# A change to a kernel

A Trainium2 kernel in Tile. Each change is traced through the code before it is run; then its result is given, and at the end why.

## The inputs

From the reference program:

~~~python
D_MODEL = 1024
BATCH = 1
SEQ = 256
DEPTH = 2
N_A = DEPTH // 2
N_B = DEPTH - N_A
D_FF = 2816
LRU_WIDTH = D_MODEL
LRU_BLOCKS = 4
LRU_BW = LRU_WIDTH // LRU_BLOCKS
CONV_W = 4
LRU_C = 8.0
N_HEADS = 16
HEAD_DIM = 64
D_ATTN = N_HEADS * HEAD_DIM
Q_BLOCK = 128
EPS = 1e-6
GRID_W = 64
CTX_LEN = 256
FOUR_GROUPS = 4
FOUR_GC = D_MODEL // 8
FOUR_WIDTH = FOUR_GROUPS * FOUR_GC
NA_HEADS = 8
NA_HEAD_DIM = D_MODEL // 16
NA_WIDTH = NA_HEADS * NA_HEAD_DIM
NA_WIN_ROWS = 8
NA_WIN_COLS = 16
POOL_SIZES = (2, 4, 8, 16)
POOL_GC = D_MODEL // len(POOL_SIZES)
MLP_HIDDEN = 4 * D_MODEL
N_MOD = 6
RMS_EPS = 1e-6
N_EVEN = (DEPTH + 1) // 2
N_ODD = DEPTH // 2
_drawn_inputs = setup_inputs
def setup_inputs(seed=0):
    out = dict(first_inputs(seed))
    for name, value in second_inputs(seed + 1).items():
        if name != "x":
            out[name + "_2"] = value
    return out
def setup_inputs(seed=0):
    import zlib
    import numpy as np
    out = dict(_drawn_inputs(seed))
    spreads = {}
    factors = {'ffn1_norm': 8.0,
     'mix_norm': 4.568,
     'a_b_r': 8.0,
     'a_b_i': 8.0,
     'kv_norm': 5.112,
     'k_norm': 8.0,
     'q_norm': 8.0,
     'ffn2_norm': 8.0,
     'norm1_g_2': 7.466,
     'norm2_g_2': 14.7,
     'q_norm_g_2': 24.853,
     'k_norm_g_2': 8.0,
     'rpb_2': 64.0,
     'pool_scale_2': 28.168}
    for name, (base, spread) in spreads.items():
        noise = np.random.default_rng([zlib.crc32(name.encode()), seed]).standard_normal(out[name].shape)
        drawn = base * np.exp(spread * noise) if base else spread * noise
        out[name] = __import__('jax').numpy.asarray(drawn.astype(out[name].dtype))
    for name, factor in factors.items():
        out[name] = (out[name] * factor).astype(out[name].dtype)
    return out
~~~

## The kernel

This version passes the check below. Parts that the changes do not touch are left out, as marked.

~~~python
from contextlib import ExitStack
import numpy as np
import concourse.bass as bass
import concourse.tile as tile
from concourse import mybir
F32 = mybir.dt.float32
F32R = mybir.dt.float32r
AF = mybir.ActivationFunctionType
ALU = mybir.AluOpType
AX = mybir.AxisListType
P = 128
S = 256
D = 1024
DFF = 2816
HID = 4096
EPS = 1e-6
BIG = 1e30
FLUSH_AT = 4
FLUSH_T = 6
TAIL = 1
AHEAD = 600
ACT, ACC = 32, 1
LS, LN = (2, 4), (3, 6)
PIN_E, PIN_M = -1, -2
PIECE = 1024
TAGS, BUFS = {k: 't' for k in ('sq', 'n', 'mn', 'mv', 'q', 'gs', 'mr', 'on', 'y', 'rp', 's', 'p', 'pT','st','sg','wT')}, {'t': 6}
STEPS = ((2, 1), (3, 1))
TICKS = (0, 3)
ODD = 3
WARM, SETUP = 15, 2
EVEN_LOAD, EVEN_PART, EVEN_F = (6, 8, 10, 12), (14, 15, 16, 17), (0, 2, 5, 6, 7, 8)
STICK_LOAD, STICK_PART, STICK_Q = (9, 13), (15, 16, 16, 16), (None, 3)
PIN1 = lambda s, l: s.gains[2]
STICK_N = ((0, 0), (5, 5))
def _chunks(n):
    out = []
    c = 0
    while c < n:
        w = min(512, n - c)
        out.append((c, w))
        c += w
    return out
def _groups(rows, w):
    kt, per = rows // P, 2048 // w
    return [(k, min(per, kt - k)) for k in range(0, kt, per)]
def _pack_tile(w, k0, nk, c0, wd):
    return w[k0 * P : (k0 + nk) * P, c0 : c0 + wd].reshape(nk, P, wd).transpose(1, 0, 2).reshape(P, nk * wd)
def _plan(rows, cols):
    off, plan = 0, []
    for c0, wd in _chunks(cols):
        parts = []
        for k0, nk in _groups(rows, wd):
            parts.append((k0, nk, off))
            off += P * nk * wd
        plan.append((c0, wd, parts))
    return plan, off
def _pack(w):
    plan, total = _plan(*w.shape)
    out = np.empty(total, w.dtype)
    for c0, wd, parts in plan:
        for k0, nk, off in parts:
            out[off : off + P * nk * wd] = _pack_tile(w, k0, nk, c0, wd).reshape(-1)
    return out
def _col(v):
    return np.asarray(v).reshape(-1, P).T
def _turned(x):
    return np.ascontiguousarray(x.T.reshape(4, 2, P, S).transpose(0, 2, 1, 3).reshape(4 * P, 2 * S))
_WEIGHTS = {}
for _l in range(2):
    _WEIGHTS[f"f1a{_l}"] = ("ffn1_w13", _l, D, 2 * DFF)
    _WEIGHTS[f"f1b{_l}"] = ("ffn1_w2", _l, DFF, D)
    _WEIGHTS[f"f2a{_l}"] = ("ffn2_w13", _l, D, 2 * DFF)
    _WEIGHTS[f"f2b{_l}"] = ("ffn2_w2", _l, DFF, D)
    _WEIGHTS[f"m1{_l}"] = ("w_mlp1_2", _l, D, HID)
    _WEIGHTS[f"m2{_l}"] = ("w_mlp2_2", _l, HID, D)
_WEIGHTS["win"] = ("a_w_in", 0, D, 2 * D)
_WEIGHTS["wout"] = ("a_w_out", 0, D, D)
_WEIGHTS["kv"] = ("w_kv", None, D, 2 * D)
_WEIGHTS["wq"] = ("b_w_q", 0, D, D)
_WEIGHTS["wo"] = ("b_w_o", 0, D, D)
_WEIGHTS["wie"] = ("w_in_even_2", 0, D, 2 * D)
_WEIGHTS["woe"] = ("w_out_even_2", 0, D, D)
_VECS = {}
def _vec_table():
    names = []
    for l in range(2):
        names += [(f"ffn1_norm{l}", 8), (f"mix_norm{l}", 8), (f"ffn2_norm{l}", 8), (f"norm1{l}", 8), (f"norm2{l}", 8)]
        names += [(f"b_mod{l}", 48)]
    names += [("kv_norm", 8), ("conv_w", 32), ("conv_b", 8), ("b_r", 8), ("b_i", 8), ("lam", 8)]
    names += [("pool_scale", 8), ("k_norm", 1), ("q_norm", 1), ("k_norm2", 1), ("q_norm2", 1)]
    off = 0
    for n, w in names:
        _VECS[n] = (off, w)
        off += w
    return off
_NV = _vec_table()
def _layout(inputs):
    g = {k: np.asarray(v) for k, v in inputs.items()}
    a = {}
    a["x"] = _turned(g["x"][0])
    a["ctx"] = _turned(g["ctx_2"][0])
    for name, (src, l, _, _) in _WEIGHTS.items():
        w = g[src] if l is None else g[src][l]
        a[name] = np.concatenate([_pack(w[:, :DFF]), _pack(w[:, DFF:])]) if w.shape[1] == 2 * DFF else _pack(w)
    for l in range(2):
        a[f"mod{l}"] = np.ascontiguousarray(g["w_mod_2"][l].T.reshape(24, 2, P, D).transpose(0, 2, 1, 3)).reshape(-1)
    a["c"] = np.concatenate([g["c_2"][0], g["c_ctx_2"]])
    vec = np.zeros((P, _NV), np.float32)
    def put(name, cols):
        o, w = _VECS[name]
        vec[:, o : o + w] = cols
    for l in range(2):
        put(f"ffn1_norm{l}", _col(g["ffn1_norm"][l]))
        put(f"mix_norm{l}", _col(g["mix_norm"][l]))
        put(f"ffn2_norm{l}", _col(g["ffn2_norm"][l]))
        put(f"norm1{l}", _col(g["norm1_g_2"][l]))
        put(f"norm2{l}", _col(g["norm2_g_2"][l]))
        put(f"b_mod{l}", _col(g["b_mod_2"][l]))
    put("kv_norm", _col(g["kv_norm"]))
    put("conv_w", np.concatenate([_col(g["a_conv_w"][0][k]) for k in range(4)], axis=1))
    put("conv_b", _col(g["a_conv_b"][0]))
    put("b_r", _col(g["a_b_r"][0]))
    put("b_i", _col(g["a_b_i"][0]))
    put("lam", _col(g["a_lambda"][0]))
    put("pool_scale", _col(g["pool_scale_2"][0]))
    for name, src in (("k_norm", "k_norm"), ("q_norm", "q_norm"), ("k_norm2", "k_norm_g_2"), ("q_norm2", "q_norm_g_2")):
        v = g[src].reshape(-1)
        put(name, np.concatenate([v, v]).reshape(P, 1))
    a["vec"] = vec
    for name, src in (("wr", "a_w_r"), ("wi", "a_w_i")):
        a[name] = np.ascontiguousarray(g[src][0].reshape(4, 2, P, 256).transpose(2, 0, 1, 3).reshape(P, 2048))
    a["wpool"] = np.ascontiguousarray(g["w_pool_2"][0].reshape(4, 2, P, 256).transpose(2, 0, 1, 3).reshape(P, 2048))
    rpb = g["rpb_2"][0]
    q = np.arange(64)
    start = np.clip(q - 8, 0, 48)
    k = np.arange(64)
    inside = (k[None, :] >= start[:, None]) & (k[None, :] < start[:, None] + 16)
    dc = np.clip(k[None, :] - q[:, None] + 15, 0, 30)
    bias = np.empty((2, 64, 8, 6, 64), np.float32)
    for rp in range(2):
        for s in range(6):
            bias[rp, :, :, s, :] = np.where(inside[:, None, :], rpb[:, 5 + s - rp, :][:, dc].transpose(1, 0, 2), -BIG)
    bias = bias.reshape(P, 2, 4, 384)
    a["rpb"] = np.concatenate([bias[:, :, :2], np.zeros((P, 2, 1, 384), np.float32), bias[:, :, 2:]], axis=2).reshape(P, 2 * 5 * 384)
    i = np.arange(P)
    ident = np.eye(P, dtype=np.float32)
    flip = ident[::-1]
    hidden = np.where(i[:, None] + i[None, :] <= 127, -BIG, 0.0)
    n = np.arange(S)
    ang = 2.0 * np.pi * (np.outer(n, n) % S) / S
    fn = np.concatenate([np.cos(ang), np.sin(ang)], axis=1) / np.sqrt(S * P)
    fn = fn.reshape(2, P, 2 * S).transpose(1, 0, 2).reshape(P, 4 * S)
    angc = 2.0 * np.pi * (np.outer(i, i) % P) / P
    fc = np.concatenate([np.cos(angc), -np.sin(angc)], axis=1)
    pool = np.zeros((4, S, S))
    for gi, w in enumerate((2, 4, 8, 16)):
        lo, hi = np.clip(n - w // 2, 0, S), np.clip(n + w - w // 2, 0, S)
        for t in range(S):
            pool[gi, lo[t] : hi[t], t] = 1.0 / (hi[t] - lo[t])
            pool[gi, t, t] -= 1.0
    pool = pool.reshape(4, 2, P, S).transpose(2, 0, 1, 3).reshape(P, 8 * S)
    a["con"] = np.concatenate([ident, flip, hidden], axis=1).astype(np.float32)
    a["dft"] = np.concatenate([fn.astype(np.float32), g["w_four_2"][0].transpose(1, 0, 2).reshape(P, 512), fc.astype(np.float32)], axis=1)
    a["pool"] = pool.astype(np.float32)
    return a
def v2(t):
    return t.rearrange("p (b n) -> p b n", b=2)
class _Kernel:
    def __init__(self, ctx, tc, dram, out, stop=None):
        self.tc, self.nc, self.dram, self.out, self.stop = tc, tc.nc, dram, out, stop
        pool = lambda name, bufs, **k: ctx.enter_context(tc.tile_pool(name=name, bufs=bufs, **k))
        self.const = pool("const", 1)
        self.raw_p = pool("raw", 4)
        self.hi_p = pool("hi", 4)
        self.lo_p = pool("lo", 4)
        self.act_p = pool("act", ACT)
        self.acc_p = pool("acc", ACC)
        self.junk_p = pool("junk", 1)
        self.sm_p = pool("sm", 6)
        self.ps = pool("ps", 6, space=bass.MemoryType.PSUM)
        self.pt = pool("pt", 2, space=bass.MemoryType.PSUM)
        self.background = []
        self.deferred = []
        self.marks = []
        self.steps = []
        self.early = {}
        self.gains = {}
    def vec(self, name, k=0, n=None):
        o, w = _VECS[name]
        return self.vecs[:, o + k : o + (w if n is None else k + n)]
    def slot(self, name, dtype=F32, shape=(P, 512)):
        tag = TAGS.get(name, "a")
        return self.act_p.tile(list(shape), dtype, tag=tag, name=name, bufs=BUFS.get(tag, ACT))
    def pair(self):
        return self.slot("ah", F32R), self.slot("al", F32R)
    def behind(self, ins):
        return self.tc.issue_after(ins.ins)
    def ahead(self):
        return self.tc.high_priority(AHEAD)
    def next_chunk(self, name, i):
        return self.chunk(name, i, self.marks[-2:-1])
    def bank(self, name="mm"):
        return self.ps.tile([P, 512], F32, tag="mm", name=name)
    def tbank(self, name="tr"):
        return self.pt.tile([P, 512], F32, tag="tr", name=name)
    def split(self, src, hi, lo, engine=None):
        nc = self.nc
        nc.scalar.activation(out=hi, in_=src, func=AF.Copy)
        (engine or nc.vector).tensor_tensor(out=lo, in0=src, in1=hi.bitcast(F32), op=ALU.subtract)
    def raw_tile(self):
        return self.raw_p.tile([P, 2048], F32, tag="raw", name="raw")
    def raw(self, name, off, n):
        if (name, off) in self.early:
            return self.early.pop((name, off))
        t = self.raw_tile()
        self.nc.sync.dma_start(t[:, :n], self.dram[name][off : off + P * n].rearrange("(p n) -> p n", p=P))
        return t
    def wsplit(self, t, n, small):
        hi = self.hi_p.tile([P, 2048], F32R, tag="hi", name="hi")
        lo = self.lo_p.tile([P, 2048], F32R, tag="lo", name="lo")
        piece = 512 if small else PIECE
        for i in range(0, n, piece):
            sl = slice(i, min(n, i + piece))
            self.split(t[:, sl], hi[:, sl], lo[:, sl])
        return hi, lo
    def parts(self, name, parts, wd, pins=(), rider=None):
        out = []
        for k0, nk, off in parts:
# ... lines 229 to 234 left out
            for j in range(nk):
                sl = slice(j * wd, (j + 1) * wd)
                out.append((k0 + j, hi[:, sl], lo[:, sl]))
                if rider is not None:
                    rider(k0 + j, raw[:, sl])
        return out
    def chunk(self, name, i, pins=(), rider=None):
        _, rows, cols = _WEIGHTS[name][1:]
        plan, _ = _plan(rows, cols)
        _, wd, parts = plan[i]
        return wd, self.parts(name, parts, wd, pins, rider)
    def shifted_chunk(self, name, i, sh):
        acc = self.acc_p.tile([P, 512], F32, tag="acc", name="acc")
        def rider(k, w):
            with self.ahead():
                self.scaled_sum(acc, w, sh[:, k : k + 1], k == 0)
        return self.chunk(name, i, rider=rider), acc
    def scaled_sum(self, acc, w, s, first):
        if first:
            self.nc.vector.tensor_scalar(out=acc, in0=w, scalar1=s, scalar2=None, op0=ALU.mult)
        else:
            self.nc.vector.scalar_tensor_tensor(out=acc, in0=w, scalar=s, in1=acc, op0=ALU.mult, op1=ALU.add)
    def chunk_ff(self, name, part, c, pins=()):
        base = part * P * (D // P) * DFF
        c0, wd = _chunks(DFF)[c]
        parts = [(k0, nk, base + P * (D // P) * c0 + P * k0 * wd) for k0, nk in _groups(D, wd)]
        return wd, self.parts(name, parts, wd, pins)
    def mm_token(self, ps, a, t, w, first, last, lo=None):
        nc = self.nc
        k, wh, wl = w
        ah, al = a[k // 2]
        o = (k % 2) * S + t * P
        ah, al = ah[:, o : o + P], al[:, o : o + P]
        if lo != 1:
            nc.tensor.matmul(ps, lhsT=ah, rhs=wh, start=first, stop=False)
            nc.tensor.matmul(ps, lhsT=ah, rhs=wl, start=False, stop=False)
        if lo != 0:
            nc.tensor.matmul(ps, lhsT=al, rhs=wh, start=False, stop=last)
# ... lines 273 to 286 left out
    def defer(self, fn):
        self.deferred.append(fn)
    def flush(self, n=None):
        todo, self.deferred = self.deferred[:n], self.deferred[len(self.deferred[:n]):]
        for fn in todo:
            fn()
    def stages(self, n, *fns, fill=None):
        fill = fill or {}
        for i in range(n + max(lag for _, lag in fns)):
            if i:
                self.flush()
            for fn, lag in reversed(fns):
                if 0 <= i - lag < n:
                    fn(i - lag)
            for fn in fill.get(i, ()):
                fn()
    def unit(self, a, t, chunk, name="mm"):
        wd, ws = chunk
        ps = self.bank(name)
        n = len(self.deferred)
        for i, w in enumerate(ws):
            if i == min(FLUSH_AT, len(ws) - 1):
                self.flush(n)
            self.mm_token(ps[:, :wd], a, t, w, i == 0, i == len(ws) - 1)
        return ps
    def lead_units(self, a, chunk, name="mm"):
        wd, ws = chunk
        ps = [self.bank(name), self.bank(name)]
        with ExitStack() as stack:
            for k2 in range(len(ws) // 2):
                if k2 == 2:
                    self.flush()
                for t in range(2):
                    if (k2, t) in STEPS:
# ... lines 321 to 326 left out
    def turned(self, a, chunk, done, name="mm", lead=False):
        wd, ws = chunk
        nb = wd // S
        if lead:
            banks = [self.bank(name) for _ in range(nb)]
            with ExitStack() as stack:
                for k2 in range(len(ws) // 2):
                    if k2 >= 2:
                        self.flush()
                    for j in range(nb):
                        if (k2, j) in STEPS:
# ... lines 338 to 346 left out
        for j in range(nb):
            ps = self.bank(name)
            for b in range(2):
                n = len(self.deferred)
                for i, w in enumerate(ws):
                    if i == FLUSH_T:
                        self.flush(n)
                    self.mm_turned(ps, a, 2 * j + b, w, i == 0, i == len(ws) - 1)
            done(j, ps)
    def transpose4(self, src, n=4):
        ps = self.tbank()
        for j in range(n):
            self.nc.tensor.transpose(ps[:, j * P : (j + 1) * P], src[:, j * P : (j + 1) * P], self.ident)
        return ps
    def split_tr(self, src, dst, half, t):
        ps = self.transpose4(src)
        for j in range(2):
            if t == 0:
                dst[2 * half + j] = self.pair()
            tr = ps[:, j * S : (j + 1) * S].rearrange("p (b n) -> p b n", b=2)
            hi, lo = (v2(z)[:, :, t * P : (t + 1) * P] for z in dst[2 * half + j])
            self.split(tr, hi, lo)
    def squares(self, k2, src):
        sq = self.slot("sq")
        self.nc.scalar.activation(out=sq, in_=src, func=AF.Square)
        if k2 == 0:
            self.acc_sq = sq
        else:
            self.nc.gpsimd.tensor_tensor(out=self.acc_sq, in0=self.acc_sq, in1=sq, op=ALU.add)
    def fold(self, sq):
        self.nc.gpsimd.tensor_tensor(out=sq[:, 0:S], in0=sq[:, 0:S], in1=sq[:, S : 2 * S], op=ALU.add)
        return sq[:, 0:S]
    def rstd(self, parts, want, tag="rs"):
# ... lines 380 to 386 left out
        ms = self.sm_p.tile([P, 2], F32, tag="ms", name="ms")
        rs = self.sm_p.tile([P, 2], F32, tag=tag, name="rs")
        nc.vector.tensor_scalar(out=ms, in0=ps[:, 0:2], scalar1=1.0 / D, scalar2=EPS, op0=ALU.mult, op1=ALU.add)
        nc.gpsimd.tensor_tensor(out=rs, in0=ms, in1=self.mhalf[:, 0:2], op=ALU.pow)
        if not want:
            return rs, None
        diag = self.slot("diag")
# ... lines 394 to 398 left out
    def spread(self, diag):
        ps = self.tbank()
        self.norm_mm = self.nc.tensor.matmul(ps[:, 0:S], lhsT=self.ones, rhs=diag[:, 0:S], start=True, stop=True)
        return ps[:, 0:S]
    def later_norm(self, parts, want, done, soon=False):
        def one():
            rs, diag = self.rstd(parts, want)
            if not want:
                done(rs, None)
                return
            def two():
                r = self.slot("R")
                ps = self.spread(diag)
                if soon:
                    done(rs, r[:, 0:S], ps)
                    return
                self.nc.scalar.activation(out=r[:, 0:S], in_=ps, func=AF.Copy)
                done(rs, r[:, 0:S])
            (self.steps.append if soon else self.defer)(two)
        (self.steps.append if soon else self.defer)(one)
    def step(self, stack):
        if self.steps:
            self.steps.pop(0)()
            stack.enter_context(self.behind(self.norm_mm))
# ... lines 423 to 435 left out
    def set_norm(self, rs, r):
        self.rs, self.R = rs, r
    def prep(self, gain, k2, xT, want=True):
        xT[k2] = self.gained(self.x[k2], k2, self.vec(gain))
        self.squares(k2, self.x[k2])
        if k2 == 3:
            self.later_norm([self.fold(self.acc_sq)], want, self.set_norm)
    def load(self):
        nc = self.nc
        con = self.const.tile([P, 3 * P], F32, name="con")
        self.x = [self.const.tile([P, 512], F32, name=f"x{k}") for k in range(4)]
        self.vecs = self.const.tile([P, _NV], F32, name="vecs")
        self.ones = self.const.tile([P, P], F32, name="ones")
        nc.gpsimd.memset(self.ones, 1.0)
        self.mhalf = self.const.tile([P, 16], F32, name="mhalf")
        nc.gpsimd.memset(self.mhalf, -0.5)
        warm = self.tbank()
        for _ in range(WARM):
            nc.tensor.matmul(warm[:, 0:P], lhsT=self.ones, rhs=self.ones, start=True, stop=True)
        nc.sync.dma_start(self.vecs, self.dram["vec"])
        first = [self.raw_tile() for _ in range(2)]
        for k in range(4):
            nc.sync.dma_start(self.x[k], self.dram["x"][k * P : (k + 1) * P])
            src = self.dram["f1a0"][(k // 2) * P * 2048 : (k // 2 + 1) * P * 2048].rearrange("(p n) -> p n", p=P)
            for i in range(2):
                sl = slice((k % 2) * 1024 + i * 512, (k % 2) * 1024 + (i + 1) * 512)
                nc.sync.dma_start(first[k // 2][:, sl], src[:, sl])
        for i in range(2):
            self.early["f1a0", i * P * 2048] = first[i]
        self.con = con
        self.ident = con[:, 0:P]
        self.flip = con[:, P : 2 * P]
        self.hidden = con[:, 2 * P : 3 * P]
    def tick(self):
        if self.background:
            self.background.pop(0)()
    def residual(self, k2, ps, scale):
        nc = self.nc
        x = self.x[k2]
        if isinstance(scale, float):
            nc.vector.scalar_tensor_tensor(out=x, in0=ps, scalar=scale, in1=x, op0=ALU.mult, op1=ALU.add)
            return
        for b in range(2):
            sl = slice(b * S, (b + 1) * S)
            nc.vector.scalar_tensor_tensor(
                out=x[:, sl], in0=ps[:, sl], scalar=scale[:, 2 * k2 + b : 2 * k2 + b + 1], in1=x[:, sl], op0=ALU.mult, op1=ALU.add
            )
    def by_token(self, out, ps, op=ALU.mult):
        self.nc.vector.tensor_tensor(out=v2(out), in0=v2(ps), in1=self.R.unsqueeze(1).to_broadcast([P, 2, S]), op=op)
    def ffn(self, a_name, b_name, xT, after, before=None, inject=None, first=False):
# ... lines 486 to 488 left out
        def gate_done(c, j, ps):
            s = s_[j] = self.slot("gs")
            self.by_token(s, ps)
            nc.scalar.activation(out=s, in_=s, func=AF.Silu)
            nc.gpsimd.tensor_tensor(out=v2(s), in0=v2(s), in1=self.R.unsqueeze(1).to_broadcast([P, 2, S]), op=ALU.mult)
        def up_done(c, j, ps):
            s = s_.pop(j)
            nc.vector.tensor_tensor(out=s, in0=ps, in1=s, op=ALU.mult)
            hi, lo = hT[2 * c + j] = self.pair()
            self.split(s, hi, lo)
        for c in range(nch):
# ... lines 500 to 506 left out
            self.turned(xT, gate, lambda j, ps: gate_done(c, j, ps), "g", lead=c == 0)
            if c == 0 and before is not None:
                before()
            up = self.chunk_ff(a_name, 1, c)
            self.turned(xT, up, lambda j, ps: up_done(c, j, ps), "u")
            if (c in TICKS and not first) or (c >= 3 and first):
                self.tick()
            if c == 0 and inject is not None:
                self.flush()
                inject()
        self.gemm2(b_name, hT, 0.5, after)
    def gemm2(self, name, aT, scale, after):
# ... lines 519 to 525 left out
        for h in range(2):
            _, wd, parts = plan[h]
            banks, tiles = [None, None], {}
            for i, j in order:
                n = len(self.deferred)
                if i == 0:
                    banks[j] = self.bank("o")
                if i not in tiles:
                    tiles[i] = self.parts(name, parts[i : i + 1], wd, marks[h : h + 1] if np_ <= 2 else ())
                for b in range(2):
# ... lines 536 to 539 left out
                step += 1
                self.flush(n)
                if i == np_ - 1:
                    self.residual(2 * h + j, banks[j], scale)
                    after(2 * h + j)
    def gemm2_parts(self, name, aT, scale, after):
        _, rows, cols = _WEIGHTS[name][1:]
        plan, _ = _plan(rows, cols)
        tiles = {}
        def load(h, i, pins=()):
            _, wd, parts = plan[h]
            tiles[h, i] = self.parts(name, parts[i : i + 1], wd, pins)
        def part(h, i, j):
            n = len(self.deferred)
            ps = self.bank("o")
            if (h, i) not in tiles:
                load(h, i)
            ws = tiles[h, i]
            for b in range(2):
                for w in ws:
                    self.mm_turned(ps, aT, 2 * j + b, w, w is ws[0], w is ws[-1])
            self.flush(n)
            self.residual(2 * h + j, ps, scale)
            if i == len(plan[h][2]) - 1:
                after(2 * h + j)
        return load, part
    def decay_rate(self):
        nc = self.nc
        t = lambda n: self.const.tile([P, 8], F32, name=n)
# ... lines 569 to 587 left out
    def const_raw(self, name, n, width):
        per = 2048 // width
        out = []
        for i in range(0, n, per):
            m = min(per, n - i)
            t = self.raw_p.tile([P, 2048], F32, tag="raw", name=name)
            self.nc.sync.dma_start(t[:, : m * width], self.dram[name][:, i * width : (i + m) * width])
            out += [t[:, j * width : (j + 1) * width] for j in range(m)]
        return out
    def rglru(self, xT, after):
# ... lines 598 to 615 left out
            self.marks.append(mark)
        for c in range(2):
            self.turned(xT, self.chunk("win", 2 + c), lambda j, ps: rec_done(c, j, ps), lead=c == 0)
        wr, wi = self.const_raw("wr", 4, 512), self.const_raw("wi", 4, 512)
        tt, ii, e0 = [], [], []
        def gate_done(c, j, ps):
            self.by_token(gT[2 * c + j], ps)
        def gates(b):
            tt.append(self.slot("tt")), ii.append(self.slot("ii"))
            for w, bias, dst in ((wr, "b_r", tt[b]), (wi, "b_i", ii[b])):
                ps = self.bank()
                for d in range(2):
                    for c in range(2):
                        nc.tensor.matmul(
                            ps[:, d * S : (d + 1) * S], lhsT=w[b][:, c * 256 + d * P : c * 256 + (d + 1) * P],
                            rhs=xc[b][:, c * S : (c + 1) * S], start=c == 0, stop=c == 1,
                        )
                for d in range(2):
                    self.last = nc.scalar.activation(
                        out=dst[:, d * S : (d + 1) * S], in_=ps[:, d * S : (d + 1) * S], func=AF.Sigmoid, bias=self.vec(bias, 2 * b + d, 1)
                    )
            nc.gpsimd.tensor_tensor(out=ii[b], in0=ii[b], in1=xc[b], op=ALU.mult)
        self.turned(xT, self.chunk("win", 0), lambda j, ps: gate_done(0, j, ps))
        for b in range(4):
            gates(b)
            if b == 0:
                self.decay_rate()
        for b in range(4):
            e0.append(self.slot("e0"))
            for d in range(2):
                f, sl = 2 * b + d, slice(d * S, (d + 1) * S)
                with self.behind(self.last):
                    nc.scalar.activation(out=e0[b][:, sl], in_=tt[b][:, sl], func=AF.Exp, scale=self.rate8[:, f : f + 1])
                    i2 = nc.scalar.activation(out=tt[b][:, sl], in_=tt[b][:, sl], func=AF.Tanh, scale=self.rate4[:, f : f + 1])
            nc.vector.tensor_scalar(out=e0[b], in0=e0[b], scalar1=1.0, scalar2=None, op0=ALU.add)
            p = self.slot("rp")
            nc.vector.scalar_tensor_tensor(out=p, in0=tt[b], scalar=1.0, in1=e0[b], op0=ALU.add, op1=ALU.mult)
            nc.vector.scalar_tensor_tensor(out=e0[b], in0=p, scalar=-4.0, in1=e0[b], op0=ALU.add, op1=ALU.mult)
        with self.behind(i2):
            for b in range(4):
                i3 = nc.scalar.activation(out=tt[b], in_=tt[b], func=AF.Sqrt)
        for b in range(4):
            nc.vector.scalar_tensor_tensor(out=tt[b], in0=e0[b], scalar=-0.5, in1=tt[b], op0=ALU.mult, op1=ALU.mult)
            nc.vector.tensor_scalar(out=e0[b], in0=e0[b], scalar1=-0.5, scalar2=-1.0, op0=ALU.mult, op1=ALU.add)
            nc.gpsimd.tensor_tensor(out=ii[b], in0=ii[b], in1=tt[b], op=ALU.mult)
            for d in range(2):
                sl = slice(d * S, (d + 1) * S)
                nc.vector.tensor_tensor_scan(
                    out=rec[b][:, sl], data0=e0[b][:, sl], data1=ii[b][:, sl], initial=0.0, op0=ALU.mult, op1=ALU.add
                )
        self.turned(xT, self.chunk("win", 1), lambda j, ps: gate_done(1, j, ps))
        aT = [None] * 4
        def gated():
            self.flush()
            with self.behind(i3):
                for b in range(4):
                    nc.scalar.activation(out=gT[b], in_=gT[b], func=AF.Gelu_apprx_tanh)
            for b in range(4):
                y = self.slot("y")
                nc.gpsimd.tensor_tensor(out=y, in0=gT[b], in1=rec[b], op=ALU.mult)
                aT[b] = self.pair()
                self.split(y, *aT[b])
        self.context_gemm(gated)
        self.gemm2("wout", aT, 1.0, after)
    def head_scale(self, ps, rs, r):
        nc = self.nc
        sq = self.slot("sq")
        mark = nc.scalar.activation(out=sq, in_=ps, func=AF.Square, scale=1.0 if rs is None else rs)
        nc.vector.tensor_reduce(out=r, in_=sq.rearrange("p (h d) -> p h d", h=8), axis=AX.X, op=ALU.add)
        nc.gpsimd.tensor_scalar(out=r, in0=r, scalar1=1.0 / 64, scalar2=EPS, op0=ALU.mult, op1=ALU.add)
        nc.gpsimd.tensor_tensor(out=r, in0=r, in1=self.mhalf[:, 0:8], op=ALU.pow)
        if rs is not None:
            nc.gpsimd.tensor_scalar(out=r, in0=r, scalar1=rs, scalar2=None, op0=ALU.mult)
        return mark
    def heads_out(self, n, gain, dst, t):
        def later():
            tr = self.transpose4(n)
            for j in range(2):
                self.nc.scalar.activation(
                    out=dst[j].rearrange("p (c n) -> p c n", c=2)[:, :, t * P : (t + 1) * P],
                    in_=tr[:, j * 256 : (j + 1) * 256].rearrange("p (c n) -> p c n", c=2), func=AF.Copy, scale=gain,
                )
        return later
    def head_norm(self, ps, rs, gain, dst, t, put=None):
        put = put or (lambda i, fn: self.defer(fn))
        r = self.sm_p.tile([P, 8], F32, tag="hr", name="hr")
        mark = self.head_scale(ps, rs, r)
        def later():
            n = self.slot("n")
            self.nc.vector.tensor_tensor(
                out=n.rearrange("p (h d) -> p h d", h=8), in0=ps.rearrange("p (h d) -> p h d", h=8),
                in1=r.unsqueeze(2).to_broadcast([P, 8, 64]), op=ALU.mult,
            )
            put(1, self.heads_out(n, gain, dst, t))
        put(0, later)
        return mark
    def kv_prep(self):
        self.kv_aT = [self.gained(self.x[k2], k2, self.vec("kv_norm"), True) for k2 in range(4)]
        rs = self.rs
        def turn():
            ps = self.tbank()
            self.nc.tensor.matmul(ps[:, 0:2], lhsT=self.flip, rhs=rs, start=True, stop=True)
            self.kv_rs = self.sm_p.tile([P, 2], F32, tag="rsr", name="rsr", bufs=1)
            self.nc.vector.tensor_copy(out=self.kv_rs, in_=ps[:, 0:2])
        self.defer(turn)
    def kv_gemm(self):
        nc = self.nc
        self.kT = [self.slot("kT") for _ in range(4)]
        self.v = [[self.slot("kv") for _ in range(2)] for _ in range(2)]
        for c in range(4):
            ch = self.chunk("kv", c)
            for r in range(2):
                rs = self.kv_rs[:, 1 - r : 2 - r]
                ps = self.unit(self.kv_aT, r, ch)
                if c < 2:
                    self.head_norm(ps, rs, self.vec("k_norm"), self.kT[2 * c : 2 * c + 2], r)
                else:
                    nc.scalar.activation(out=self.v[r][c - 2], in_=ps, func=AF.Copy, scale=rs)
    def stick(self, xT, after):
        nc = self.nc
        qT = [self.slot("qT") for _ in range(4)]
        pin = [None, None]
        fill = {}
        at = lambda step, fn: fill.setdefault(step, []).append(fn)
        def q_done(c, t, ps):
            put = (lambda i, fn: at(STICK_N[t][i], fn)) if c else None
            self.marks.append(self.head_norm(ps, self.rs[:, t : t + 1], self.qgain, qT[2 * c : 2 * c + 2], t, put))
        for t, ps in enumerate(self.lead_units(xT, self.chunk("wq", 0))):
            q_done(0, t, ps)
        wq = self.chunk("wq", 1)
        q_unit = lambda t: q_done(1, t, self.unit(xT, t, wq))
        aT = [None] * 4
        o, p_, wt = {}, {}, {}
        flat = lambda a: a.rearrange("p b n -> p (b n)")
        def scores(h):
            pair, base = h // 2, 64 * (h % 2)
            rows = slice(base, base + 64)
            q = qT[pair // 2][rows, (pair % 2) * S : (pair % 2 + 1) * S]
            k = self.kT[pair // 2][rows, (pair % 2) * S : (pair % 2 + 1) * S]
            z = self.bank("z")
            nc.tensor.matmul(z[:, 0:S], lhsT=self.mask[:, 0:P], rhs=self.mask[:, P : 3 * P], start=True, stop=False, skip_group_check=True)
            nc.tensor.matmul(z[:, 0:P], lhsT=q[:, 0:P], rhs=k[:, P:S], start=False, stop=False, skip_group_check=True)
            nc.tensor.matmul(z[:, P : 3 * P], lhsT=q[:, P:S], rhs=k, start=False, stop=True, skip_group_check=True)
            p, st, sg = self.stay[h % len(self.stay)], self.slot("st", F32, (P, 3, 129)), self.slot("sg", F32, (P, 3, P))
            z3 = z[:, 0:384].rearrange("p (b n) -> p b n", b=3)
            nc.scalar.activation(out=p[:, :, 1:129], in_=z3, func=AF.Sigmoid, scale=-1.0)
            pin[1] = nc.scalar.activation(out=sg, in_=z3, func=AF.Sigmoid)
            pin[0] = nc.vector.tensor_tensor_scan(
                out=flat(st), data0=flat(p), data1=flat(self.fresh), initial=0.0, op0=ALU.mult, op1=ALU.add
            )
            nc.gpsimd.tensor_tensor(out=sg, in0=sg, in1=st[:, :, 0:128], op=ALU.mult)
            p_[h] = flat(sg)
        def turn(h):
            tr = self.transpose4(p_.pop(h), 3)
            wt[h] = self.slot("wT", F32, (P, 384))
            if h % 2:
                nc.scalar.activation(out=wt[h], in_=tr[:, 0:384], func=AF.Copy)
            else:
                nc.vector.tensor_copy(out=wt[h], in_=tr[:, 0:384])
        def weigh(h):
            half, hh = divmod(h, 8)
            if hh == 0:
                o[half] = [self.bank("o"), self.bank("o")]
            wT = wt.pop(h)
            v = [self.v[r][half][:, hh * 64 : (hh + 1) * 64] for r in range(2)]
            od = [o[half][t][:, hh * 64 : (hh + 1) * 64] for t in range(2)]
            nc.tensor.matmul(od[0], lhsT=wT[:, 0:P], rhs=v[1], start=True, stop=True)
            nc.tensor.matmul(od[1], lhsT=wT[:, P : 2 * P], rhs=v[0], start=True, stop=False)
            nc.tensor.matmul(od[1], lhsT=wT[:, 2 * P : 3 * P], rhs=v[1], start=False, stop=True)
            if hh == 7:
                for t in range(2):
                    s = self.slot("on")
                    nc.scalar.activation(out=s, in_=o[half][t], func=AF.Copy)
                    self.defer(lambda t=t, s=s: self.split_tr(s, aT, half, t))
        load, part = self.gemm2_parts("wo", aT, 1.0, after)
        for t, step in enumerate(STICK_Q):
            if step is None:
                q_unit(t)
            else:
                at(step, lambda t=t: q_unit(t))
        self.flush()
        for n in range(2):
            at(STICK_LOAD[n], lambda n=n: load(n, 0, list(pin)))
            for j in range(2):
                at(STICK_PART[2 * n + j], lambda n=n, j=j: part(n, 0, j))
        self.stages(16, (scores, 0), (turn, LS[0]), (weigh, LS[1]), fill=fill)
        self.flush()
        for h in range(2):
            for j in range(2):
                part(h, 1, j)
    def mod_pieces(self, l):
        nc = self.nc
        pieces = []
        def piece(n):
            w = self.raw(f"mod{l}", n * P * 2 * D, 2 * D)
            for s, cols in [(self.silu_c, self.mod[l])] + ([(self.silu_x, self.modx)] if l == 0 and n < 8 else []):
                for b in range(2):
                    junk = self.junk_p.tile([P, D], F32, tag="junk", name="junk")
                    nc.vector.tensor_tensor_reduce(
                        out=junk, in0=w[:, b * D : (b + 1) * D], in1=s, scale=1.0, scalar=0.0, op0=ALU.mult, op1=ALU.add,
                        accum_out=cols[:, 2 * n + b : 2 * n + b + 1],
                    )
        for n in range(24):
            pieces.append(lambda n=n: piece(n))
            if l == 0 and n == 7:
                pieces += [lambda: (self.ctx_gain(), self.context_prep()), self.context_turn]
        pieces.append(lambda: self.mod_done(l))
        return pieces
    def ctx_gain(self):
        self.nc.gpsimd.tensor_tensor(out=self.modx, in0=self.modx, in1=self.vec("b_mod0", 0, 16), op=ALU.add)
        self.nc.gpsimd.tensor_scalar(out=self.Gx, in0=self.modx[:, 8:16], scalar1=1.0, scalar2=None, op0=ALU.add)
        self.nc.gpsimd.tensor_tensor(out=self.Gx, in0=self.Gx, in1=self.vec("norm10"), op=ALU.mult)
    def mod_done(self, l):
        nc = self.nc
        m = self.mod[l]
        nc.gpsimd.tensor_tensor(out=m, in0=m, in1=self.vec(f"b_mod{l}"), op=ALU.add)
        for i in range(2):
            g = self.G[l][i]
            nc.gpsimd.tensor_scalar(out=g, in0=m[:, 24 * i + 8 : 24 * i + 16], scalar1=1.0, scalar2=None, op0=ALU.add)
            nc.gpsimd.tensor_tensor(out=g, in0=g, in1=self.vec(f"norm{i + 1}{l}"), op=ALU.mult)
        if l:
            nc.gpsimd.tensor_tensor(out=m[:, 16:24], in0=m[:, 16:24], in1=self.vec("pool_scale"), op=ALU.mult)
    def modulated(self, n, k2, G, sh):
        nc = self.nc
        hi, lo = self.pair()
        v = self.slot("mv")
        for b in range(2):
            sl, k = slice(b * S, (b + 1) * S), slice(2 * k2 + b, 2 * k2 + b + 1)
            self.last = nc.scalar.activation(out=hi[:, sl], in_=n[:, sl], func=AF.Identity, scale=G[:, k], bias=sh[:, k])
            nc.vector.tensor_scalar(out=v[:, sl], in0=n[:, sl], scalar1=G[:, k], scalar2=sh[:, k], op0=ALU.mult, op1=ALU.add)
        nc.vector.tensor_tensor(out=lo, in0=v, in1=hi.bitcast(F32), op=ALU.subtract)
        return hi, lo
    def scaled(self, r, G, sh):
        nc = self.nc
        hi, lo = self.pair()
        v = self.slot("mv")
        for b in range(2):
            sl, k = slice(b * S, (b + 1) * S), slice(b, b + 1)
            nc.vector.scalar_tensor_tensor(out=v[:, sl], in0=self.x[0][:, sl], scalar=G[:, k], in1=r, op0=ALU.mult, op1=ALU.mult)
            nc.scalar.activation(out=hi[:, sl], in_=v[:, sl], func=AF.Identity, bias=sh[:, k])
        for b in range(2):
            sl, k = slice(b * S, (b + 1) * S), slice(b, b + 1)
            nc.vector.scalar_tensor_tensor(
                out=lo[:, sl], in0=v[:, sl], scalar=sh[:, k], in1=hi[:, sl].bitcast(F32), op0=ALU.add, op1=ALU.subtract
            )
        return hi, lo
    def prep_mod(self, l, which, k2, ops):
        nc = self.nc
        G, sh = self.G[l][which], self.mod[l][:, 24 * which : 24 * which + 8]
        ops[0][k2] = self.gained(self.x[k2], k2, G)
        if k2 < 3:
            self.squares(k2, self.x[k2])
            if k2 == 2:
                self.sq3 = self.fold(self.acc_sq)
            return
        sq = self.slot("sq")
        nc.scalar.activation(out=sq, in_=self.x[3], func=AF.Square)
        def done(rs, r, ps):
            self.set_norm(rs, r)
            ops[1][0] = self.scaled(ps, G, sh)
            nc.scalar.activation(out=r, in_=ps, func=AF.Copy)
            def rest():
                for k in range(1, 4):
                    n = self.slot("mn")
                    nc.gpsimd.tensor_tensor(out=v2(n), in0=v2(self.x[k]), in1=r.unsqueeze(1).to_broadcast([P, 2, S]), op=ALU.mult)
                    ops[1][k] = self.modulated(n, k, G, sh)
                    self.marks.append(self.last)
            if (which, l) == (0, 0):
                self.rest = rest
            else:
                rest()
        self.later_norm([self.sq3, sq[:, 0:S], sq[:, S : 2 * S]], True, done, True)
    def mlp(self, l, ops, after):
        nc = self.nc
        hT = [None] * (HID // S)
        a, b = f"m1{l}", f"m2{l}"
        def done(c, j, ps):
            r = self.slot("mr")
            nc.scalar.activation(out=r, in_=ps, func=AF.Relu)
            nc.vector.tensor_tensor(out=r, in0=ps, in1=r, op=ALU.mult)
            hT[2 * c + j] = self.pair()
            self.split(r, *hT[2 * c + j])
        def first_done(j, ps):
            s, r = self.slot("gs"), self.slot("mr")
            self.by_token(s, ps)
            for b in range(2):
                sl, col = slice(b * S, (b + 1) * S), shw[:, 2 * j + b : 2 * j + b + 1]
                nc.scalar.activation(out=r[:, sl], in_=s[:, sl], func=AF.Relu, bias=col)
                nc.vector.scalar_tensor_tensor(out=r[:, sl], in0=s[:, sl], scalar=col, in1=r[:, sl], op0=ALU.add, op1=ALU.mult)
            hT[j] = self.pair()
            self.split(r, *hT[j])
        ch, acc = self.shifted_chunk(a, 0, self.mod[l][:, 24:32])
        shw = self.sm_p.tile([P, 4], F32, tag="shw", name="shw", bufs=1)
        self.defer(
            lambda: nc.vector.tensor_reduce(
                out=shw, in_=self.transpose4(acc).rearrange("p (b k) -> p b k", b=4), axis=AX.X, op=ALU.add
            )
        )
        self.turned(ops[0], ch, first_done, lead=True)
        for c in range(1, 8):
            ch = self.chunk(a, c, self.marks[PIN_M:][:1] if c == 2 else PIN1(self, l) if c == 1 else ())
            if c >= 2:
                self.tick()
                self.tick()
            self.turned(ops[1], ch, lambda j, ps: done(c, j, ps), lead=c == 1)
        while self.background:
            self.tick()
        self.gemm2(b, hT, self.mod[l][:, 40:48], after)
    def context_prep(self):
        nc = self.nc
        src = [self.slot("ctx") for _ in range(4)]
        for k in range(4):
            nc.sync.dma_start(src[k], self.dram["ctx"][k * P : (k + 1) * P])
            self.squares(k, src[k])
        self.ctx_n = src
        def done(rs, r):
            for n in src:
                nc.gpsimd.tensor_tensor(out=v2(n), in0=v2(n), in1=r.unsqueeze(1).to_broadcast([P, 2, S]), op=ALU.mult)
        self.later_norm([self.fold(self.acc_sq)], True, done)
    def context_turn(self):
        self.ctx_aT = [self.modulated(n, k, self.Gx, self.modx[:, 0:8]) for k, n in enumerate(self.ctx_n)]
    def context_gemm(self, between):
        nc = self.nc
        self.kx = [self.slot("kx") for _ in range(2)]
        self.vx = [self.slot("vx") for _ in range(2)]
        for c in range(2, 4):
            ch = self.chunk("wie", c)
            if c == 3:
                between()
            for t in range(2):
                ps = self.unit(self.ctx_aT, t, ch)
                if c == 2:
                    mark = self.head_norm(ps, None, self.vec("k_norm2"), self.kx, t)
                else:
                    mark = nc.scalar.activation(out=self.vx[t], in_=ps, func=AF.Copy)
            self.marks.append(mark)
    def even(self, ops, after):
        nc = self.nc
        f = [None, None]
        qT = [self.slot("q2") for _ in range(2)]
        kT = [self.slot("k2") for _ in range(2)]
        v = [self.slot("v2") for _ in range(2)]
        def evac(c, t, ps):
            if c == 0:
                nc.scalar.activation(out=f[t], in_=ps, func=AF.Copy)
            elif c == 1:
                self.head_norm(ps, None, self.qgain2, qT, t)
            elif c == 2:
                self.head_norm(ps, None, self.vec("k_norm2"), kT, t)
            else:
                nc.scalar.activation(out=v[t], in_=ps, func=AF.Copy)
        ch, acc = self.shifted_chunk("wie", 1, self.mod[0][:, 0:8])
        shw = self.slot("shw")
        def shift():
            ps = self.tbank()
            nc.tensor.matmul(ps, lhsT=self.ones, rhs=acc, start=True, stop=True)
            nc.scalar.activation(out=shw, in_=ps, func=AF.Copy)
        self.defer(shift)
        qs = []
        for t, ps in enumerate(self.lead_units(ops[0], ch)):
            q = self.slot("q")
            nc.vector.scalar_tensor_tensor(out=q, in0=ps, scalar=self.rs[:, t : t + 1], in1=shw, op0=ALU.mult, op1=ALU.add)
            qs.append(q)
# ... lines 979 to 993 left out
        aT = [None] * 4
        o, l, pp, pt, pin = [None, None], [None, None], {}, {}, [None, None]
        def scores(i):
            t, h = divmod(i, 8)
            if h == 0:
                l[t] = self.sm_p.tile([P, 8], F32, tag=f"l{t}", name="l", bufs=1)
# ... lines 1000 to 1010 left out
            m = self.sm_p.tile([P, 1], F32, tag="m", name="m")
            pin[0] = nc.vector.tensor_tensor_reduce(
                out=p.rearrange("p (b n) -> p b n", b=2), in0=sc.rearrange("p (b n) -> p b n", b=2), in1=bz, scale=-1.0, scalar=BIG,
                op0=ALU.add, op1=ALU.min, accum_out=m,
            )
            pin[1] = nc.scalar.activation(out=p, in_=p, func=AF.Exp, bias=m, scale=-1.0, accum_out=l[t][:, h : h + 1])
            pp[i] = p
        def turn(i):
            tr = self.transpose4(pp.pop(i))
            pt[i] = self.slot("pT")
            nc.scalar.activation(out=pt[i], in_=tr, func=AF.Copy)
# ... lines 1022 to 1040 left out
        def f_unit(t):
            f[t] = self.slot("f")
            evac(0, t, self.unit(xT, t, f_w))
        def four_w():
            for i in range(2):
                ps = self.bank("cw")
                nc.tensor.matmul(ps, lhsT=fc[:, i * P : (i + 1) * P], rhs=wf, start=True, stop=True)
                t = self.slot("cw")
                nc.scalar.activation(out=t, in_=ps, func=AF.Copy)
                cw.append(t)
        def four_n(gr):
# ... lines 1052 to 1059 left out
            def later():
                for i in range(2):
                    nc.tensor.matmul(
                        of[g2][:, gg * S : (gg + 1) * S], lhsT=cw[i][:, gr * P : (gr + 1) * P], rhs=a[:, i * S : (i + 1) * S], start=i == 0, stop=i == 1
                    )
                if gg == 0:
                    return
                aT[g2] = self.pair()
                self.split(of[g2], *aT[g2])
            self.defer(later)
        load, part = self.gemm2_parts("woe", aT, self.mod[0][:, 16:24], after)
        f_unit(0)
        fill = {}
        at = lambda step, fn: fill.setdefault(step, []).append(fn)
        at(EVEN_F[0], lambda: f_unit(1))
        at(EVEN_F[1], four_w)
        for gr in range(4):
            at(EVEN_F[2 + gr], lambda gr=gr: four_n(gr))
        for n in range(4):
            at(EVEN_LOAD[n], lambda n=n: load(n % 2, n // 2, list(pin)))
            at(EVEN_PART[n], lambda n=n: part(n // 2, 0, n % 2))
        self.stages(16, (scores, 0), (turn, LN[0]), (weigh, LN[1]), fill=fill)
        self.flush()
        for h in range(2):
            for j in range(2):
# ... lines 1085 to 1099 left out
    def odd(self, u, after):
# ... lines 1101 to 1105 left out
        for i in range(2):
            acc = self.acc_p.tile([P, 512], F32, tag="acc", name="acc")
# ... lines 1108 to 1145 left out
    def setup(self):
        nc = self.nc
        tl = lambda n, w: self.const.tile([P, w], F32, name=n)
# ... lines 1149 to 1155 left out
        c = self.const.tile([P, 2 * D], F32, name="c")
# ... lines 1157 to 1159 left out
        self.fresh = self.const.tile([P, 3, 129], F32, name="fresh")
# ... lines 1161 to 1163 left out
        for i in range(3):
            p = self.const.tile([P, 3, 129], F32, name=f"stay{i}")
# ... lines 1166 to 1168 left out
        self.mask = self.const.tile([P, 3 * P], F32R, name="mask")
# ... lines 1170 to 1172 left out
    def run(self):
        stop = self.stop
        new = lambda: [None] * 4
        self.load()
        a = new()
        for k in range(4):
# ... lines 1179 to 1188 left out
        for name, phase, gain, want in first:
            b = new() if gain is not None else two()
            if name == stop:
                phase(a, self.emit)
                return
            if gain is not None:
                phase(a, lambda k2: self.prep(gain, k2, b, want))
            else:
# ... lines 1197 to 1212 left out
    def emit(self, k2):
        self.nc.sync.dma_start(self.out[k2 * P : (k2 + 1) * P], self.x[k2])
def _build(arrays, stop=None):
    import concourse.bacc as bacc
    nc = bacc.Bacc("TRN2", target_bir_lowering=False, num_devices=1)
    dram = {n: nc.dram_tensor(f"in_{n}_dram", a.shape, mybir.dt.from_np(a.dtype), kind="ExternalInput").ap() for n, a in arrays.items()}
    out = nc.dram_tensor("out_0_dram", (4 * P, 2 * S), F32, kind="ExternalOutput").ap()
    with tile.TileContext(nc, schedule_with_timeline_sim=True) as tc, ExitStack() as ctx:
        _Kernel(ctx, tc, dram, out, stop).run()
    return nc
def kernel(**inputs):
    from concourse.bass_utils import run_bass_kernel_spmd
    arrays = _layout(inputs)
    nc = _build(arrays)
    r = run_bass_kernel_spmd(nc, [{f"in_{n}_dram": a for n, a in arrays.items()}], core_ids=[0])
    return r.results[0]["out_0_dram"].reshape(4, P, 2, S).transpose(3, 0, 2, 1).reshape(1, S, D)
~~~

## The check

Each version is built for the chip and then run in the instruction-level simulator with its race detector on. The run must end, and the outputs must be finite and agree with the reference within bounds. A version can fail by a data race, a semaphore race, a deadlock, NaN or inf, wrong values, a read of memory that it has not written, or a refusal by the build. The simulator fills memory that was never written with NaN and refuses most reads of bytes that still belong to an earlier tile. Tile gives a tile its slot at its first write; tiles of one tag take their slots in the order in which the code first writes them, while other ready work may be reordered; a deadlock over slots is found when the kernel is built. The race detector takes semaphore waits and drains, with what follows from them, as order. Queue order serves between TensorE's matmuls and transposes, except in the row-tile case below; on another engine it does not order a compute instruction's write after an earlier compute instruction's read, whatever the distance. It also counts as data races, when nothing orders them, two engines on one PSUM bank and 32-partition quadrant, reads included; two matmuls from different row tiles of one tiling mode into one bank and quadrant; and two Pool instructions in which different Q7 cores both read or both write the same 16 partitions, the cores being counted from each operand's start partition. A wait on an engine's compute instruction covers its earlier compute instructions. Most reads of SBUF or PSUM bytes last written under another tensor's name are refused, padding included.

## Change 1, to the kernel above

~~~diff
--- before.py
+++ after.py
@@ -20,7 +20,7 @@
 TAIL = 1
 AHEAD = 600
 ACT, ACC = 32, 1
-LS, LN = (2, 4), (3, 6)
+LS, LN = (3, 6), (3, 6)
 PIN_E, PIN_M = -1, -2
 PIECE = 1024
 TAGS, BUFS = {k: 't' for k in ('sq', 'n', 'mn', 'mv', 'q', 'gs', 'mr', 'on', 'y', 'rp', 's', 'p', 'pT','st','sg','wT')}, {'t': 6}
@@ -29,9 +29,9 @@
 ODD = 3
 WARM, SETUP = 15, 2
 EVEN_LOAD, EVEN_PART, EVEN_F = (6, 8, 10, 12), (14, 15, 16, 17), (0, 2, 5, 6, 7, 8)
-STICK_LOAD, STICK_PART, STICK_Q = (9, 13), (15, 16, 16, 16), (None, 3)
+STICK_LOAD, STICK_PART, STICK_Q = (5, 10, 14, 15), (15, 15, 16, 17), (0, 0)
 PIN1 = lambda s, l: s.gains[2]
-STICK_N = ((0, 0), (5, 5))
+STICK_N = ((0, 2), (2, 4))
 def _chunks(n):
     out = []
     c = 0
@@ -795,7 +795,9 @@
                 at(step, lambda t=t: q_unit(t))
         self.flush()
         for n in range(2):
-            at(STICK_LOAD[n], lambda n=n: load(n, 0, list(pin)))
+            for i in range(2):
+                if STICK_LOAD[n + 2 * i] is not None:
+                    at(STICK_LOAD[n + 2 * i], lambda n=n, i=i: load(n, i, list(pin)))
             for j in range(2):
                 at(STICK_PART[2 * n + j], lambda n=n, j=j: part(n, 0, j))
         self.stages(16, (scores, 0), (turn, LS[0]), (weigh, LS[1]), fill=fill)
~~~

### Trace

1. Hunks in order.
 - `LS` goes from (2, 4) to (3, 6): `turn` and `weigh` in `stick` lag three and six steps. This touches tag `t` (6 slots), `pt` (2 banks) and `mm` (6 banks).
 - `STICK_LOAD` gets four entries, `STICK_PART` becomes (15, 15, 16, 17), and `STICK_Q` goes from (None, 3) to (0, 0). These touch the hi/lo/raw slots and the place of both `q_unit` calls.
 - `STICK_N` becomes ((0, 2), (2, 4)): the steps of `later` and `heads_out` for c = 1.
 - The load loop now also places part i = 1 of each half.

2. Loads, indexed by `n + 2 * i`: load(0,0) at step 5, load(1,0) at 10, load(0,1) at 14, load(1,1) at 15. Each takes one [P, 2048] hi and one lo tile (4 k-tiles of 512). Do four live loads exceed four slots? The earlier holders are the two chunks of `wq`, two tiles each, and their last readers are `lead_units` and the step-0 `q_unit` calls. Four slots suffice. `pin` is filled by `scores` before the fills of its step. The body of `parts` is partly left out.

3. Parts. `weigh(7)` runs at step 13 and defers two `split_tr`; the flush that opens step 14 runs both, so aT[0] and aT[1] exist by then. part(0,0,0) at 15 needs k = 0..3, which is aT[0..1]. `weigh(15)` runs at step 21, the last of 22 steps, and the flush after `stages` makes aT[2..3] before `part(h, 1, j)`. The order holds.

4. Tag `t`. At a middle step i, after `weigh` and `turn`, the live tiles are sg(i-1), sg(i-2), wT(i-3), wT(i-4) and wT(i-5); sg(i) makes six and st(i) a seventh. Is this a cycle? `weigh(i-5)` frees wT(i-5) and needs only wT(i-5), v and the `o` banks; the transposes of `turn(i-2)` free sg(i-2) and need only a `pt` bank. Neither needs a later `t` slot. At step 13 the two `on` tiles come in too: the transposes of `turn(10)` release sg(10) for the second one. This costs stalls, but no cycle shows.

5. The c = 1 queries. Fill step 0 holds q_unit(0) and q_unit(1). `put(0, later)` for t = 0 appends to `fill[0]` while that list is being iterated, and Python's loop reaches the new entry. Its `heads_out` goes to step 2. For t = 1 `later` runs at 2 and `heads_out` at 4. qT[2] is first read by `scores(8)` at step 8, so these come in time.

6. The c = 0 queries. `q_done(0, t, ps)` has `put = None`, so `head_norm` uses `self.defer(fn)`: `deferred` gains later(0) and later(1). Each `later` writes `n` and then runs `put(1, self.heads_out(n, gain, dst, t))`, which is again a defer. So qT[0] is written only after two rounds of flushing.

7. Rounds before the change: `STICK_Q[0]` was None, so `q_unit(0)` ran at once. Inside `unit`, n = `len(self.deferred)` covered both `later` calls, and `self.flush(n)` at i = 4 ran them, which deferred two `heads_out`. The `self.flush()` after that loop then ran these and wrote qT[0] and qT[1].

8. Rounds after the change: both `q_unit` calls are only registered with `at(0, ...)`. The one `self.flush()` takes `todo = self.deferred[:None]`, empties the list, and runs the two `later` calls; their `heads_out` land in the new list and are not visited. Does `stages` flush before step 0? It has `if i: self.flush()`, and i is 0, so no.

9. Step 0 therefore runs `scores(0)` first: `q = qT[0][0:64, 0:256]`, then `nc.tensor.matmul(z[:, 0:P], lhsT=q[:, 0:P], ...)`. Nothing has written qT[0]; `self.slot("qT")` is only the tile() call. The `heads_out` calls come afterwards, when q_unit(0) in `fill[0]` flushes its n = 2 deferred items. Tile orders accesses as they are traced, so the late write cannot become this read's producer. Extra items already in `deferred` would not help, since a flush makes a single round. `scores(1)` at step 1 would already see qT[0] written.

10. Weighing. Step 9 is certain on every schedule and concerns the first score of the first head: a read of a query tile before its first write. The slot pressure of step 4 is only possible trouble and shows no cycle. The forecast is refusal as a read of memory never written.

Verdict before the run: it reads memory that it has not written, or goes out of bounds (chance of passing: 4 in 100).

### Result

The version read memory that it had not written, or went out of bounds.

~~~text
RuntimeError: Attempt to read data for sbuf tensor qT_8138 (id: 821) accessed memory that's potentially conflicting with
  - ah_6795 (line 193, 
~~~

## Trying a fix

Step 9 found it: the message's qT_8138 is a query tile that `scores` reads unwritten, over bytes of the earlier tile ah_6795, to whose entry line 193 belongs; the rest is cut. A second flush before `stages` supplies step 8's missing round and leaves `STICK_Q` at (0, 0).

~~~diff
--- before.py
+++ after.py
@@ -795,4 +795,5 @@
                 at(step, lambda t=t: q_unit(t))
         self.flush()
+        self.flush()
         for n in range(2):
             for i in range(2):
~~~

The first flush runs both `later` calls, the second their `heads_out`, so qT[0] and qT[1] are written before `scores(0)`; qT[2] and qT[3] follow by step 4, before step 8. The new flush needs only the two `pt` banks in turn. The hidden risk is tag `t`: seven tiles want six slots at some steps, though `weigh` and the transposes free slots without needing later ones. Four hi/lo loads fit four slots. A pass is likely. Chance of passing: 82 in 100.

The patched version passed the check.

The run confirms that one more round before `stages` cures the fault and that tag `t` builds; the patched version was not run on a chip. Nothing of the change is given up, though no unit's matmuls now stand between the two rounds. "needs only the two `pt` banks" is false: `heads_out` also first-writes qT[0] and qT[1]. The hi/lo count rests on left-out lines of `parts`. By the code, `STICK_Q` at (None, 0) would also supply the missing round, since `q_unit(0)` would again run at once; this was not run.

## Why change 1 failed

The rule comes from the code: one `flush` makes one round, so a tile behind two deferrals needs two rounds before its first reader. Before the change `q_unit(0)`, run at once, supplied the first round and the `self.flush()` after it the second.

A chip would be harmed: by the Trainium skill's TensorE page a matmul computes `lhsT.T @ rhs` from its operands, here whatever stale bytes the slot holds, giving wrong scores for head 0.

The trace in hindsight. The forecast of a refused read was right. Steps 6 to 9 decided it. Recounted, the 22 steps, `weigh(7)` at 13, the loads at 5, 10, 14 and 15, and seven wanted tiles on six `t` slots hold. Step 10 expected memory never written; the message shows that the bytes still belonged to an earlier tile, though the query tile itself was unwritten. The slot doubt of step 4 gave no build refusal: the patched version keeps the same `LS` and passes. Step 2 leaned on the partly unseen `parts`, without consequence.

To carry over. When a change moves work that also drained a deferred queue, count the rounds of deferral behind each tile and the flushes left before its first reader, step 0 included.
